# A change to a kernel

A Trainium2 kernel in Tile. Each change is traced through the code before it is run; then its result is given, and at the end why.

## The inputs

From the reference program:

~~~python
D_MODEL = 2048
BATCH = 1
SEQ = 256
DEPTH = 1
CONV_WIDTH = D_MODEL // 2
CONV_K = 3
HEAD_DIM = 128
ATTN_WIDTH = D_MODEL // 2
N_HEADS = ATTN_WIDTH // HEAD_DIM
D_FF = 4 * D_MODEL
BLOCK_Q = 128
EPS = 1e-6
SPLIT_SIZES = (CONV_WIDTH, CONV_WIDTH, CONV_WIDTH,
               ATTN_WIDTH, ATTN_WIDTH, ATTN_WIDTH,
               N_HEADS, D_MODEL, D_MODEL)
IN_COLS = sum(SPLIT_SIZES)
SPLIT_POINTS = tuple(int(v) for v in np.cumsum(SPLIT_SIZES)[:-1])
MIX_WIDTH = D_MODEL
ATTN_WIDTH_2 = MIX_WIDTH // 2
ATTN_HEADS = ATTN_WIDTH_2 // HEAD_DIM
POOL_WIDTH = MIX_WIDTH - ATTN_WIDTH_2
POOL_WINDOWS = (2, 4, 8, 16)
POOL_GROUPS = len(POOL_WINDOWS)
POOL_GROUP_WIDTH = POOL_WIDTH // POOL_GROUPS
IN_WIDTH = 3 * ATTN_WIDTH_2 + POOL_WIDTH
MOBA_BLOCK = 256
MOBA_TOPK = 3
Q_CHUNK = 64
REL_BUCKETS = 32
REL_MAX_DIST = 1024
D_FF_2 = 256 * ((8 * D_MODEL // 3 + 255) // 256)
CONV_WIDTH_2 = 3
NEG = -1e30
_drawn_inputs = setup_inputs
def setup_inputs(seed=0):
    out = dict(first_inputs(seed))
    for name, value in second_inputs(seed + 1).items():
        if name != "x":
            out[name + "_2"] = value
    return out
def setup_inputs(seed=0):
    import zlib
    import numpy as np
    out = dict(_drawn_inputs(seed))
    spreads = {}
    factors = {'b_gate': 8.0,
     'g_mlp': 3.001,
     'attn_norm_g_2': 4.535,
     'q_norm_g_2': 8.0,
     'k_norm_g_2': 8.0,
     'ffn_norm_g_2': 4.358,
     'conv_b_2': 8.0}
    for name, (base, spread) in spreads.items():
        noise = np.random.default_rng([zlib.crc32(name.encode()), seed]).standard_normal(out[name].shape)
        drawn = base * np.exp(spread * noise) if base else spread * noise
        out[name] = __import__('jax').numpy.asarray(drawn.astype(out[name].dtype))
    for name, factor in factors.items():
        out[name] = (out[name] * factor).astype(out[name].dtype)
    return out
~~~

## The kernel

This version passes the check below. Parts that the changes do not touch are left out, as marked.

~~~python
import heapq
import math
from contextlib import ExitStack
import numpy as np
import concourse.bass as bass
import concourse.tile as tile
from concourse import mybir
from concourse._compat import with_exitstack
F32 = mybir.dt.float32
F32R = mybir.dt.float32r
AF = mybir.ActivationFunctionType
OP = mybir.AluOpType
AX = mybir.AxisListType
PSUM = bass.MemoryType.PSUM
DRAM = bass.MemoryType.DRAM
P = 128
T = 256
TB = T // P
D = 2048
NH = 8
W1 = 1024
FF1 = 8192
FF2 = 5632
EPS = 1e-6
NEG = -1e30
CW = 512
MAXCOL = 384
C_IDENT, C_TRI, C_MASK, C_OH, C_MG = 0, 128, 256, 384, 768
C_ALL = C_MG + 4 * 384
def shape_constants():
    c = np.zeros((P, C_ALL), np.float32)
    i = np.arange(P)
    c[:, C_IDENT:C_IDENT + P] = np.eye(P)
    c[:, C_TRI:C_TRI + P] = i[:, None] <= i[None, :]
    c[:, C_MASK:C_MASK + P] = np.where(i[None, :] <= i[:, None], 0.0, NEG)
    n = np.maximum(np.arange(T), 16).astype(np.float32)
    steps = np.log(n / np.float32(16)) / np.float32(math.log(64)) * np.float32(16)
    bucket = np.where(np.arange(T) < 16, np.arange(T), np.minimum(16 + steps.astype(np.int32), 31))
    for m in range(383):
        dist = 255 - m
        if dist >= 0:
            c[bucket[dist], C_OH + m] = 1.0
        else:
            c[32, C_OH + m] = NEG
    s, t = np.arange(T)[:, None], np.arange(T)[None, :]
    for g, w in enumerate((2, 4, 8, 16)):
        mean = np.where((s <= t) & (s > t - w), 1.0 / np.minimum(t + 1, w), 0.0) - (s == t)
        c[:, C_MG + g * 384:C_MG + g * 384 + 256] = mean[:P]
        c[:, C_MG + g * 384 + 256:C_MG + (g + 1) * 384] = mean[P:, P:]
    return c
@with_exitstack
def tile_two_blocks(
    ctx: ExitStack, tc: tile.TileContext,
    x, g_mix, w_in, b_f, b_gate, conv_w, w_conv_out, w_attn_out, w_mix_out, g_mlp, w_ff1, w_ff2,
    g_final, attn_norm_g_2, w_in_2, q_norm_g_2, k_norm_g_2, rel_bias_2, pool_w_2, pool_scale_2,
    w_out_2, ffn_norm_g_2, w_up_2, conv_w_2, conv_b_2, w_down_2, cst, out,
):
    nc = tc.nc
    V, S, TE = nc.vector, nc.scalar, nc.tensor
    def pool(name, bufs, space=None):
        kw = {"space": space} if space else {}
        return ctx.enter_context(tc.tile_pool(name=name, bufs=bufs, **kw))
    const = pool("const", 1)
    raw_p = pool("raw", 4)
    wh_p = pool("wh", 4)
    wl_p = pool("wl", 4)
    k_p = pool("kk", 11)
    z_p = pool("z", 4)
    s_p = pool("s", 2)
    pt_p = pool("pt", 3)
    bg_p = pool("bg", 2)
    st_p = pool("st", 4)
    dr_p = pool("dr", 1, DRAM)
    acc_p = pool("acc", 2, PSUM)
    tr_p = pool("tr", 4, PSUM)
    ctx.enter_context(tc.manual_schedule())
    tasks, seq, now, ready = [], [0], [0], set()
# ... lines 78 to 83 stand in the diff
        ready.update(keys)
    def run_due(most=2):
        while tasks and most and tasks[0][0] <= now[0]:
            run_one()
            most -= 1
    def need(key):
        while key not in ready:
            run_one()
    xs = [const.tile([P, TB, CW], F32, name=f"x{n}") for n in range(4)]
    xr = x[0].rearrange("(b p) d -> p b d", p=P)
    cc = const.tile([P, 384], F32, name="cc")
    gm_rows = const.tile([16, P], F32, name="gm_rows")
    nc.scalar.dma_start(cc, cst[:, 0:384])
    nc.sync.dma_start(xs[0], xr[:, :, 0:CW])
    nc.scalar.dma_start(gm_rows, g_mix[0].rearrange("(b c) -> b c", c=P))
    ident = cc[:, C_IDENT:C_IDENT + P]
    tri = cc[:, C_TRI:C_TRI + P]
    mask = cc[:, C_MASK:C_MASK + P]
    chunks, before = [], {}
    def add_chunk(w, row0s, c0, ncol, acts, evac):
        chunks.append((w, row0s, c0, ncol, acts, evac))
    K = {}
    def kt_tile(key):
        K[key] = k_p.tile([P, 2, 4, T], F32R, tag="k", name="k_" + key.replace(" ", "_"))
        return K[key]
# ... lines 109 to 146 stand in the diff
            S.activation(junk, xs[n][:, tb, :], AF.Square, accum_out=part[:, tb, n:n + 1])
    def rstd_of(part, name):
        tot = st_p.tile([P, 2], F32, tag="tot", name="tot")
        V.tensor_reduce(tot, part, AX.X, OP.add)
        y = const.tile([P, 2], F32, name=name)
        rstd(y, tot, D, 2)
        return y
    def part_tile(name):
        return const.tile([P, TB, 4], F32, name=name)
    R = {}
# ... lines 157 to 164 stand in the diff
        TE.transpose(p[:, 0, 0:16], gm_rows, ident[0:16, 0:16])
        V.tensor_copy(gm, p[:, 0, 0:16])
    vcol = const.tile([P, 10, 16], F32, name="vcol")
    VEC = {"g_mlp": 0, "g_final": 1, "attn_g": 2, "ffn_g": 3, "cw0": 4, "cw1": 5, "cw2": 6, "ps": 7, "qn": 8, "kn": 9}
    def col(name, i):
        return vcol[:, VEC[name], i:i + 1]
    ccol = const.tile([P, 4, 88], F32, name="ccol")
    gfa = const.tile([P, 16], F32, name="gfa")
    bfb = const.tile([P, NH], F32, name="bfb")
    def load_vectors():
        rows = k_p.tile([16, 10, P], F32, tag="k", name="vrows")
        V.memset(rows, 0.0)
        for name, ap in (("g_mlp", g_mlp), ("g_final", g_final), ("attn_g", attn_norm_g_2), ("ffn_g", ffn_norm_g_2)):
            ap = ap if name == "g_final" else ap[0]
            nc.gpsimd.dma_start(rows[:, VEC[name], :], ap.rearrange("(b c) -> b c", c=P))
        nc.gpsimd.dma_start(rows[0:8, 4:7, :], conv_w[0].rearrange("j (b c) -> b j c", c=P))
        nc.gpsimd.dma_start(rows[0:8, 7, :], pool_scale_2[0].rearrange("(b c) -> b c", c=P))
        nc.gpsimd.dma_start(rows[0:1, 8, :], q_norm_g_2)
        nc.gpsimd.dma_start(rows[0:1, 9, :], k_norm_g_2)
        nc.gpsimd.dma_start(bfb, bass.AP(tensor=b_f.tensor, offset=b_f.offset, ap=[[0, P], [1, NH]]))
        def task():
            p = tr_p.tile([P, 512], F32, tag="tr", name="p_v")
            for i in range(10):
                TE.transpose(p[:, i * 16:(i + 1) * 16], rows[:, i, :], ident[0:16, 0:16])
            V.tensor_copy(vcol, p[:, 0:160].rearrange("p (a b) -> p a b", b=16))
            V.tensor_scalar(vcol[:, VEC["qn"], 0:1], vcol[:, VEC["qn"], 0:1], P ** -0.5, None, op0=OP.mult)
            V.tensor_tensor(out=gfa, in0=vcol[:, VEC["g_final"], :], in1=vcol[:, VEC["attn_g"], :], op=OP.mult)
        later(8, task, "vcol")
    def load_conv_vectors():
        rows = z_p.tile([88, 4, P], F32, tag="z", name="crows")
        nc.gpsimd.dma_start(rows[:, 0:3, :], conv_w_2[0].rearrange("j (b c) -> b j c", c=P))
        nc.gpsimd.dma_start(rows[:, 3, :], conv_b_2[0].rearrange("(b c) -> b c", c=P))
        def task():
            p = tr_p.tile([P, 512], F32, tag="tr", name="p_v")
            for i in range(4):
                TE.transpose(p[:, i * 88:(i + 1) * 88], rows[:, i, :], ident[0:88, 0:88])
# ... lines 201 to 258 stand in the diff
    lf = const.tile([P, TB, NH], F32, name="lf")
    def evac_v(i):
        def evac(acc):
            if i == 0:
                AT[1, "v"] = k_p.tile([P, TB, W1], F32, tag="k", name="k_v")
            v = AT[1, "v"]
            c0, c1 = i * 344, min(i * 344 + 344, W1)
            for tb in range(TB):
                S.activation(v[:, tb, c0:c1], acc[:, tb, 0:c1 - c0], AF.Copy, scale=R["r1"][:, tb:tb + 1])
            if i == 2:
                forget(acc[:, :, 336:344])
        return evac
    def forget(lg):
        a = st_p.tile([P, TB, NH], F32, tag="lfa", name="lfa")
        for tb in range(TB):
            V.scalar_tensor_tensor(out=lf[:, tb, :], in0=lg[:, tb, :], scalar=R["r1"][:, tb:tb + 1], in1=bfb,
                                   op0=OP.mult, op1=OP.add)
        m = st_p.tile([P, TB, NH], F32, tag="lfm", name="lfm")
        V.tensor_scalar(m, lf, 0.0, None, op0=OP.min)
        V.scalar_tensor_tensor(out=a, in0=m, scalar=2.0, in1=lf, op0=OP.mult, op1=OP.subtract)
        S.activation(a, a, AF.Exp)
        S.activation(a, a, AF.Ln, bias=1.0)
        V.tensor_tensor(out=lf, in0=m, in1=a, op=OP.subtract)
        later(3, cumulated)
    def cumulated():
        p = tr_p.tile([P, 512], F32, tag="tr", name="p_c")
        ones = const.tile([P, P], F32, name="ones")
        V.memset(ones, 1.0)
        TE.matmul(p[:, 0:8], tri, lf[:, 0, :], start=True, stop=True)
        TE.matmul(p[:, 8:16], ones, lf[:, 0, :], start=True, stop=False)
        TE.matmul(p[:, 8:16], tri, lf[:, 1, :], start=False, stop=True)
        c = const.tile([P, TB, NH], F32, name="c")
        V.tensor_copy(c, p[:, 0:16].rearrange("p (a b) -> p a b", b=NH))
        AT["c"] = c
        q = tr_p.tile([P, 512], F32, tag="tr", name="p_c")
        TE.matmul(q[0:8, 0:P], lf[:, 0, :], tri, start=True, stop=True)
        TE.matmul(q[0:8, P:T], lf[:, 0, :], ones, start=True, stop=False)
        TE.matmul(q[0:8, P:T], lf[:, 1, :], tri, start=False, stop=True)
        cn = s_p.tile([NH, T], F32, tag="s", name="cn")
        S.mul(cn, q[0:8, 0:T], -1.0)
        cd = dr_p.tile([NH, T], F32, name="cd")
        nc.gpsimd.dma_start(cd, cn)
        for half in range(2):
            nb = k_p.tile([P, 4, MAXCOL], F32, tag="k", name="k_nb")
            o = cd.offset + half * 4 * T
            nc.gpsimd.dma_start(nb[:, :, 0:P], bass.AP(tensor=cd.tensor, offset=o, ap=[[0, P], [T, 4], [1, P]]))
            nc.gpsimd.dma_start(nb[:, :, P:MAXCOL], bass.AP(tensor=cd.tensor, offset=o, ap=[[0, P], [T, 4], [1, T]]))
            for c0 in (0, T):
                V.tensor_tensor(out=nb[:, :, c0:c0 + P], in0=nb[:, :, c0:c0 + P],
                                in1=mask[:, None, :].to_broadcast([P, 4, P]), op=OP.add)
            AT[1, "nb", half] = nb
    def evac_scaled(rname, then, mult=None):
        def evac(acc):
            z = z_p.tile([P, TB, CW], F32, tag="z", name="z")
            for tb in range(TB):
                S.activation(z[:, tb, :], acc[:, tb, :], AF.Copy, scale=R[rname][:, tb:tb + 1])
            then(z)
        return evac
    def q1_done(half):
        def then(z):
            transposed(z, qk_use(1, half, 0), 2)
        return then
    def k1_done(half):
        def then(z):
# ... lines 323 to 330 stand in the diff
        def evac(acc):
            z = CV["cc", half]
            for tb in range(TB):
                V.scalar_tensor_tensor(out=z[:, tb, :], in0=acc[:, tb, :], scalar=R["r1"][:, tb:tb + 1],
                                       in1=z[:, tb, :], op0=OP.mult, op1=OP.mult)
# ... lines 336 to 364 stand in the diff
    def bcast_row(ap1d, c0, n):
        t = bg_p.tile([P, CW], F32, tag="bg", name="bg")
        nc.gpsimd.dma_start(t[:, 0:n], bass.AP(tensor=ap1d.tensor, offset=ap1d.offset + c0, ap=[[0, P], [1, n]]))
        return t
    def evac_gate(which, n):
        def evac(acc):
            z = z_p.tile([P, TB, CW], F32, tag="z", name="z_g")
            b = GT.pop(("b", which, n))
            for tb in range(TB):
                V.scalar_tensor_tensor(out=z[:, tb, :], in0=acc[:, tb, :], scalar=R["r1"][:, tb:tb + 1], in1=b,
                                       op0=OP.mult, op1=OP.add)
            S.activation(z, z, AF.Sigmoid)
            GT[which, n] = z
        return evac
    def evac_co(n):
        def evac(acc):
            z = GT["c", n]
            V.tensor_tensor(out=z, in0=z, in1=acc, op=OP.mult)
        return evac
    def evac_ao(n):
        def evac(acc):
# ... lines 386 to 392 stand in the diff
            V.tensor_tensor(out=xs[n], in0=xs[n], in1=acc, op=OP.add)
            if then:
                then(n)
        return evac
    def next_acts(name, gfn, part, rname):
        def then(n):
            if n == 0:
                need("vcol")
            to_acts(name, n, gfn(), 2)
            squares(part, n)
            if n == 3:
                R[rname] = rstd_of(part, rname)
        return then
    def evac_ff(key):
        def evac(acc):
# ... lines 408 to 415 stand in the diff
        to_acts("i", n, gfa, 2)
        squares(part2, n)
        if n == 3:
            R["rf"] = rstd_of(part2, "rf")
            for m in range(4):
                later(5 + m, lambda m=m: final_norm(m))
    def final_norm(m):
        b = bcast_row(g_final, m * CW, CW)
        for tb in range(TB):
            V.scalar_tensor_tensor(out=xs[m][:, tb, :], in0=xs[m][:, tb, :], scalar=R["rf"][:, tb:tb + 1], in1=b,
                                   op0=OP.mult, op1=OP.mult)
        squares(part3, m)
        if m == 3:
            y = rstd_of(part3, "r3")
            V.tensor_tensor(out=y, in0=y, in1=R["rf"], op=OP.mult)
# ... lines 431 to 459 stand in the diff
        nc.gpsimd.dma_start(oh, cst[0:33, C_OH:C_OH + 384])
        rb = const.tile([33, NH], F32, name="rb")
        V.memset(rb[32:33, :], 1.0)
        nc.gpsimd.dma_start(rb[0:32, :], rel_bias_2.rearrange("h b -> b h"))
        def task():
            p = tr_p.tile([P, 512], F32, tag="tr", name="p_b")
            TE.matmul(p[0:8, 0:384], rb, oh, start=True, stop=True)
            e = s_p.tile([NH, 384], F32, tag="s", name="e")
            V.tensor_copy(e, p[0:8, 0:384])
            ed = dr_p.tile([NH, P * CW], F32, name="ed")
            nc.gpsimd.dma_start(bass.AP(tensor=ed.tensor, offset=ed.offset, ap=[[P * CW, NH], [CW + 1, P], [1, 383]]),
                                e[:, None, 0:383].to_broadcast([NH, P, 383]))
            AT["ed"] = ed
        later(8, task, "ed")
    def rel_bias_tiles():
        ed = AT["ed"]
        for half in range(2):
            nb = k_p.tile([P, 4, MAXCOL], F32, tag="k", name="k_nb")
            o = ed.offset + half * 4 * P * CW + 127
            for c0, o, n in ((0, o + P, P), (P, o, T)):
                nc.gpsimd.dma_start(nb[:, :, c0:c0 + n],
                                    bass.AP(tensor=ed.tensor, offset=o, ap=[[CW, P], [P * CW, 4], [1, n]]))
            AT[2, "nb", half] = nb
    def v2_done(half):
        def evac(acc):
            need("r3")
            if half == 0:
                AT[2, "v"] = k_p.tile([P, TB, W1], F32, tag="k", name="k_v")
            v = AT[2, "v"]
            for tb in range(TB):
                S.activation(v[:, tb, half * CW:(half + 1) * CW], acc[:, tb, :], AF.Copy, scale=R["r3"][:, tb:tb + 1])
        return evac
    PW = {}
    def load_pool(half):
        raw = raw_p.tile([P, 2, 2, T], F32, tag="raw", name="raw_pw")
        nc.sync.dma_start(raw, pool_w_2[0, 2 * half:2 * half + 2].rearrange("g (k p) c -> p g k c", p=P))
        mg = z_p.tile([P, 2, 384], F32, tag="z", name="mg")
        c0 = C_MG + 2 * half * 384
        nc.gpsimd.dma_start(mg, cst[:, c0:c0 + 768].rearrange("p (g c) -> p g c", c=384))
        PW["mg"], PW["raw"] = mg, raw
    def p2_done(half):
        def then(z):
            mg, raw = PW["mg"], PW["raw"]
            def mix(gg):
                p = tr_p.tile([P, 2, T], F32, tag="tr", name="p_t")
                for j in range(2):
# ... lines 506 to 518 stand in the diff
                        n = 0
                        for kt in range(2):
                            for a, b in ((wh, 0), (wh, 1), (wl, 0)):
                                TE.matmul(p[:, co, :], a[:, gg, kt, co * P:(co + 1) * P], k[:, b, 2 * gg + kt, :],
# ... lines 523 to 532 stand in the diff
        def then(z):
# ... lines 534 to 550 stand in the diff
        return then
    G4 = [0, 512, 1024, 1536]
    wi = w_in[0]
    for i in range(3):
        add_chunk(wi, G4, 5120 + i * 344, 344, hT("h"), evac_v(i))
    for half in range(2):
        add_chunk(wi, G4, 3072 + half * CW, CW, hT("h"), evac_scaled("r1q", q1_done(half)))
        add_chunk(wi, G4, 4096 + half * CW, CW, hT("h"), evac_scaled("r1", k1_done(half)))
    for half in range(2):
        def keep_cc(z, half=half):
            CV["cc", half] = z
        add_chunk(wi, G4, 1024 + half * CW, CW, hT("h"), evac_scaled("r1", keep_cc))
        add_chunk(wi, G4, 2048 + half * CW, CW, hT("h"), evac_u(half))
        add_chunk(wi, G4, half * CW, CW, hT("h"), evac_scaled("r1", cb_done(half)))
    def load_bias(which, n):
        GT["b", which, n] = bcast_row(b_gate[0], (0 if which == "c" else D) + n * CW, CW)
    for n in range(4):
        before[len(chunks)] = lambda n=n: load_bias("c", n)
        add_chunk(wi, G4, 6152 + n * CW, CW, hT("h"), evac_gate("c", n))
        before[len(chunks)] = lambda n=n: load_bias("a", n)
        add_chunk(wi, G4, 8200 + n * CW, CW, hT("h"), evac_gate("a", n))
        add_chunk(w_conv_out[0], G4[:2], n * CW, CW, ["cy0", "cy1"], evac_co(n))
        add_chunk(w_attn_out[0], G4[:2], n * CW, CW, ["1a0", "1a1"], evac_ao(n))
    part1 = part_tile("part1")
    before[len(chunks)] = load_conv_vectors
    for n in range(4):
        add_chunk(w_mix_out[0], G4, n * CW, CW, hT("mg"),
                  evac_add(n, next_acts("f", lambda: vcol[:, VEC["g_mlp"], :], part1, "r2")))
    for blk in range(4):
        for i in range(4):
            j = 4 * blk + i
            add_chunk(w_ff1[0], G4, j * CW, CW, hT("f"), evac_ff(f"u{j}"))
        for n in range(4):
            add_chunk(w_ff2[0], [(4 * blk + i) * CW for i in range(4)], n * CW, CW, [f"u{4 * blk + i}" for i in range(4)],
                      evac_add(n, close_block if blk == 3 else None))
    wi2 = w_in_2[0]
    for half in range(2):
        if half == 0:
            before[len(chunks) + 1] = lambda: (need("r3"), need("ed"))
        add_chunk(wi2, G4, 2 * W1 + half * CW, CW, hT("i"), v2_done(half))
    for half in range(2):
        add_chunk(wi2, G4, half * CW, CW, hT("i"), evac_scaled("r3", q2_done(half)))
        add_chunk(wi2, G4, W1 + half * CW, CW, hT("i"), evac_scaled("r3", k2_done(half)))
    for half in range(2):
        before[len(chunks)] = lambda half=half: load_pool(half)
        add_chunk(wi2, G4, 3 * W1 + half * CW, CW, hT("i"), evac_scaled("r3", p2_done(half)))
    part4 = part_tile("part4")
    for n in range(4):
        add_chunk(w_out_2[0], [1024, 1536, 0, 512], n * CW, CW, ["m0", "m1", "2a0", "2a1"],
                  evac_add(n, next_acts("g", lambda: vcol[:, VEC["ffn_g"], :], part4, "r4")))
    outr = out[0].rearrange("(b p) d -> p b d", p=P)
    def store(n):
        nc.sync.dma_start(outr[:, :, n * CW:(n + 1) * CW], xs[n])
    j = 0
    for cnt in (4, 4, 3):
        js = list(range(j, j + cnt))
        j += cnt
        for jj in js:
            add_chunk(w_up_2[0], G4, jj * CW, CW, hT("g"), evac_scaled("r4", evac_up("g", jj, f"d{jj}")))
            add_chunk(w_up_2[0], G4, FF2 + jj * CW, CW, hT("g"), evac_scaled("r4", evac_up("v", jj, f"d{jj}")))
        for n in range(4):
            add_chunk(w_down_2[0], [jj * CW for jj in js], n * CW, CW, [f"d{jj}" for jj in js],
                      evac_add(n, store if j == 11 else None))
    wtiles = []
    for ci, (w, rows, c0, ncol, acts, evac) in enumerate(chunks):
        for gi, r0 in enumerate(rows):
            wtiles.append((ci, w, r0, c0, ncol, acts[gi], gi == 0, gi == len(rows) - 1, evac))
    units = [(ti, u) for ti in range(len(wtiles)) for u in range(2)]
    raws, split = {}, {}
    AHEAD, SPLIT_AHEAD = 4, 3
    def fetch(ti):
        _, w, r0, c0, ncol, *_ = wtiles[ti]
        raw = raw_p.tile([P, 4, CW], F32, tag="raw", name="raw")
        nc.sync.dma_start(raw[:, :, 0:ncol], w[r0:r0 + CW, c0:c0 + ncol].rearrange("(k p) c -> p k c", p=P))
        raws[ti] = raw
    def split_unit(ui):
        ti, u = units[ui]
        ncol = wtiles[ti][4]
        raw = raws[ti][:, 2 * u:2 * u + 2, 0:ncol]
        wh = wh_p.tile([P, 2, CW], F32R, tag="wh", name="wh")
        wl = wl_p.tile([P, 2, CW], F32R, tag="wl", name="wl")
        S.copy(wh[:, :, 0:ncol], raw)
        V.tensor_tensor(out=wl[:, :, 0:ncol], in0=raw, in1=wh[:, :, 0:ncol].bitcast(F32), op=OP.subtract)
        split[ui] = (wh, wl)
# ... lines 635 to 637 left out
    for n in range(1, 4):
        nc.sync.dma_start(xs[n], xr[:, :, n * CW:(n + 1) * CW])
# ... lines 640 to 644 left out
    need("h0 3")
# ... lines 646 to 649 left out
    V.tensor_scalar(r1q, R["r1"], P ** -0.5, None, op0=OP.mult)
# ... lines 651 to 656 left out
    for ui, (ti, u) in enumerate(units):
        ci, w, r0, c0, ncol, act, first, last, evac = wtiles[ti]
# ... lines 659 to 662 left out
        if first and u == 0:
            acc = acc_p.tile([P, TB, CW], F32, tag="acc", name="acc")
            if ci in before:
                before[ci]()
        wh, wl = split.pop(ui)
        for kk in range(2):
            kt = 2 * u + kk
            need(f"{act} {kt}")
            k = K[act]
            for tb in range(TB):
                xh, xl = (k[:, i, kt, tb * P:(tb + 1) * P] for i in range(2))
                o = acc[:, tb, 0:ncol]
                st, sp = first and kt == 0, last and kt == 3
                TE.matmul(o, xh, wh[:, kk, 0:ncol], start=st, stop=False)
                TE.matmul(o, xh, wl[:, kk, 0:ncol], start=False, stop=False)
                TE.matmul(o, xl, wh[:, kk, 0:ncol], start=False, stop=sp)
            now[0] += 1
            if not (last and kt == 3):
                run_due()
        if last and u == 1:
            evac(acc)
            run_due()
# ... lines 685 to 687 left out
def kernel(**inputs):
# ... lines 689 to 697 left out
    args.append(nc.dram_tensor("out_0_dram", (1, T, D), F32, kind="ExternalOutput").ap())
# ... lines 699 to 702 left out
~~~

## The check

Each version is built for the chip and then run in the instruction-level simulator with its race detector on. The run must end, and the outputs must be finite and agree with the reference within bounds. A version can fail by a data race, a semaphore race, a deadlock, NaN or inf, wrong values, a read of memory that it has not written, or a refusal by the build. The simulator fills memory that was never written with NaN and refuses most reads of bytes that still belong to an earlier tile. Tile gives a tile its slot at its first write; tiles of one tag take their slots in the order in which the code first writes them, while other ready work may be reordered; a deadlock over slots is found when the kernel is built.

## Change 1, to the kernel above

~~~diff
--- before.py
+++ after.py
@@ -78,6 +78,9 @@
     def later(delay, fn, *keys):
         seq[0] += 1
         heapq.heappush(tasks, (now[0] + delay, seq[0], fn, keys))
+    def chain(delay, stages, *keys, gap=1):
+        for i, fn in enumerate(stages):
+            later(delay + i * gap, fn, *(keys if i == len(stages) - 1 else ()))
     def run_one():
         _, _, fn, keys = heapq.heappop(tasks)
         fn()
@@ -109,38 +112,49 @@
     def split_out(key, j, n, p, scales=None):
         if key not in K:
             kt_tile(key)
-        k = K[key]
-        if scales is None:
-            S.copy(k[:, 0, j:j + n, :], p)
-            V.tensor_tensor(out=k[:, 1, j:j + n, :], in0=p, in1=k[:, 0, j:j + n, :].bitcast(F32), op=OP.subtract)
-            return
-        for i in range(n):
-            S.activation(k[:, 0, j + i, :], p[:, i, :], AF.Copy, scale=scales[i])
-            V.scalar_tensor_tensor(out=k[:, 1, j + i, :], in0=p[:, i, :], scalar=scales[i],
-                                   in1=k[:, 0, j + i, :].bitcast(F32), op0=OP.mult, op1=OP.subtract)
-    def transposed(z, use, delay, keys=(), gap=1):
-        def task(b):
+        hi, lo = (K[key][:, h, j:j + n, :] for h in range(2))
+        def to_hi():
+            if scales is None:
+                S.copy(hi, p)
+            else:
+                for i in range(n):
+                    S.activation(hi[:, i, :], p[:, i, :], AF.Copy, scale=scales[i])
+        def to_lo():
+            if scales is None:
+                V.tensor_tensor(out=lo, in0=p, in1=hi.bitcast(F32), op=OP.subtract)
+            else:
+                for i in range(n):
+                    V.scalar_tensor_tensor(out=lo[:, i, :], in0=p[:, i, :], scalar=scales[i],
+                                           in1=hi[:, i, :].bitcast(F32), op0=OP.mult, op1=OP.subtract)
+        return [to_hi, to_lo]
+    def transposed(z, use, delay, keys=(), gap=1, lag=1, step=1):
+        def task(b, mine):
             p = tr_p.tile([P, 2, T], F32, tag="tr", name="p_t")
             for j in range(2):
                 for tb in range(TB):
                     TE.transpose(p[:, j, tb * P:(tb + 1) * P], z[:, tb, (2 * b + j) * P:(2 * b + j + 1) * P], ident)
-            use(b, p)
+            chain(lag, use(b, p), *mine, gap=step)
         for b in range(2):
-            mine = [k for i, k in enumerate(keys) if i // 2 == b]
-            later(delay + gap * b, lambda b=b: task(b), *mine)
+            later(delay + gap * b, lambda b=b: task(b, keys[2 * b:2 * b + 2]))
     def group_keys(key):
         return [f"{key} {j}" for j in range(4)]
     ehalf = const.tile([P, 8], F32, name="ehalf")
     V.memset(ehalf, -0.5)
-    def rstd(y, total, width, n):
+    def rstd(*a):
+        for step in rstd_steps(*a):
+            step()
+    def rstd_steps(y, total, width, n):
         v = st_p.tile([P, 8], F32, tag="sv", name="sv")[:, :n]
         t = st_p.tile([P, 8], F32, tag="stt", name="stt")[:, :n]
-        V.tensor_scalar(v, total, 1.0 / width, EPS, op0=OP.mult, op1=OP.add)
-        nc.gpsimd.tensor_tensor(out=y, in0=v, in1=ehalf[:, :n], op=OP.pow)
-        V.tensor_tensor(out=t, in0=y, in1=y, op=OP.mult)
-        V.tensor_tensor(out=t, in0=t, in1=v, op=OP.mult)
-        V.tensor_scalar(t, t, -0.5, 1.5, op0=OP.mult, op1=OP.add)
-        V.tensor_tensor(out=y, in0=y, in1=t, op=OP.mult)
+        def first():
+            V.tensor_scalar(v, total, 1.0 / width, EPS, op0=OP.mult, op1=OP.add)
+            nc.gpsimd.tensor_tensor(out=y, in0=v, in1=ehalf[:, :n], op=OP.pow)
+        def newton():
+            V.tensor_tensor(out=t, in0=y, in1=y, op=OP.mult)
+            V.tensor_tensor(out=t, in0=t, in1=v, op=OP.mult)
+            V.tensor_scalar(t, t, -0.5, 1.5, op0=OP.mult, op1=OP.add)
+            V.tensor_tensor(out=y, in0=y, in1=t, op=OP.mult)
+        return first, newton
     def squares(part, n):
         for tb in range(TB):
             junk = s_p.tile([P, CW], F32, tag="junk", name="junk", bufs=1)
@@ -157,8 +171,8 @@
     def to_acts(name, n, gcol, delay):
         key = f"{name}{n}"
         def use(b, p):
-            split_out(key, 2 * b, 2, p, [gcol[:, 4 * n + 2 * b + i:4 * n + 2 * b + i + 1] for i in range(2)])
-        transposed(xs[n], use, delay, group_keys(key))
+            return split_out(key, 2 * b, 2, p, [gcol[:, 4 * n + 2 * b + i:4 * n + 2 * b + i + 1] for i in range(2)])
+        transposed(xs[n], use, delay, group_keys(key), lag=0, step=0)
     gm = const.tile([P, 16], F32, name="gm")
     def gm_cols():
         p = tr_p.tile([P, 2, T], F32, tag="tr", name="p_t")
@@ -201,58 +215,58 @@
             V.tensor_copy(ccol, p[:, 0:352].rearrange("p (a b) -> p a b", b=88))
         later(8, task, "ccol")
     AT = {}
-    def head_scores(blk, h, key):
+    def head_task(blk, h, delay):
         half, hh = divmod(h, 4)
-        qk = AT[blk, "qk", half]
-        nb = AT[blk, "nb", half]
-        s = s_p.tile([P, CW], F32, tag="s", name="s_att")[:, 0:MAXCOL]
-        p = tr_p.tile([P, 512], F32, tag="tr", name="p_s")
-        TE.matmul(p[:, 0:P], qk[:, 0, hh, 0:P], qk[:, 1, hh, 0:P], start=True, stop=True)
-        TE.matmul(p[:, P:3 * P], qk[:, 0, hh, P:T], qk[:, 1, hh, :], start=True, stop=True)
-        if blk == 1:
-            c = AT["c"]
-            V.scalar_tensor_tensor(out=s[:, 0:P], in0=p[:, 0:P], scalar=c[:, 0, h:h + 1], in1=nb[:, hh, 0:P],
-                                   op0=OP.add, op1=OP.add)
-            V.scalar_tensor_tensor(out=s[:, P:], in0=p[:, P:MAXCOL], scalar=c[:, 1, h:h + 1], in1=nb[:, hh, P:],
-                                   op0=OP.add, op1=OP.add)
-        else:
-            V.tensor_tensor(out=s, in0=p[:, 0:MAXCOL], in1=nb[:, hh, :], op=OP.add)
-        st = st_p.tile([P, 6], F32, tag="sm", name="sm")
         cols = (slice(0, P), slice(P, MAXCOL))
-        for i in range(2):
-            V.tensor_reduce(st[:, i:i + 1], s[:, cols[i]], AX.X, OP.max, negate=True)
-        for i in range(2):
-            S.activation(s[:, cols[i]], s[:, cols[i]], AF.Exp, bias=st[:, i:i + 1], accum_out=st[:, 2 + i:3 + i])
-        V.reciprocal(st[:, 4:6], st[:, 2:4])
-        for i in range(2):
-            V.tensor_scalar(s[:, cols[i]], s[:, cols[i]], st[:, 4 + i:5 + i], None, op0=OP.mult)
+        t = {}
+        def scores():
+            qk = AT[blk, "qk", half]
+            p = t["p"] = tr_p.tile([P, 512], F32, tag="tr", name="p_s")
+            TE.matmul(p[:, 0:P], qk[:, 0, hh, 0:P], qk[:, 1, hh, 0:P], start=True, stop=True)
+            TE.matmul(p[:, P:3 * P], qk[:, 0, hh, P:T], qk[:, 1, hh, :], start=True, stop=True)
+        def biased():
+            nb, p = AT[blk, "nb", half], t["p"]
+            s = t["s"] = s_p.tile([P, CW], F32, tag="s", name="s_att")[:, 0:MAXCOL]
+            st = t["st"] = st_p.tile([P, 6], F32, tag="sm", name="sm")
+            if blk == 1:
+                for i in range(2):
+                    V.scalar_tensor_tensor(out=s[:, cols[i]], in0=p[:, cols[i]], scalar=AT["c"][:, i, h:h + 1],
+                                           in1=nb[:, hh, cols[i]], op0=OP.add, op1=OP.add)
+            else:
+                V.tensor_tensor(out=s, in0=p[:, 0:MAXCOL], in1=nb[:, hh, :], op=OP.add)
+            for i in range(2):
+                V.tensor_reduce(st[:, i:i + 1], s[:, cols[i]], AX.X, OP.max, negate=True)
+        def exps():
+            s, st = t["s"], t["st"]
+            for i in range(2):
+                S.activation(s[:, cols[i]], s[:, cols[i]], AF.Exp, bias=st[:, i:i + 1], accum_out=st[:, 2 + i:3 + i])
+        def normal():
+            s, st = t["s"], t["st"]
+            V.reciprocal(st[:, 4:6], st[:, 2:4])
+            for i in range(2):
+                V.tensor_scalar(s[:, cols[i]], s[:, cols[i]], st[:, 4 + i:5 + i], None, op0=OP.mult)
         def turn():
-            p = tr_p.tile([P, 512], F32, tag="tr", name="p_p")
+            p = t["p"] = tr_p.tile([P, 512], F32, tag="tr", name="p_p")
             for i in range(3):
-                TE.transpose(p[:, i * P:(i + 1) * P], s[:, i * P:(i + 1) * P], ident)
-            pt = pt_p.tile([P, MAXCOL], F32, tag="pt", name="pt")
-            S.copy(pt, p[:, 0:MAXCOL])
-            AT[blk, "pt", h] = pt
-        later(4, turn, key)
-    def head_values(blk, h):
-        need(f"{blk}pt{h}")
-        half, hh = divmod(h, 4)
-        v, pt = AT[blk, "v"], AT[blk, "pt", h]
-        p = tr_p.tile([P, 2, T], F32, tag="tr", name="p_t")
-        TE.matmul(p[:, 0, :], v[:, 0, h * P:(h + 1) * P], pt[:, 0:T], start=True, stop=False)
-        TE.matmul(p[:, 0, P:T], v[:, 1, h * P:(h + 1) * P], pt[:, T:MAXCOL], start=False, stop=True)
-        split_out(f"{blk}a{half}", hh, 1, p[:, 0:1, :])
-    def head_task(blk, h, delay):
-        later(delay, lambda: head_scores(blk, h, f"{blk}pt{h}"))
+                TE.transpose(p[:, i * P:(i + 1) * P], t["s"][:, i * P:(i + 1) * P], ident)
+        def keep():
+            t["pt"] = pt_p.tile([P, MAXCOL], F32, tag="pt", name="pt")
+            S.copy(t["pt"], t["p"][:, 0:MAXCOL])
+        def values():
+            v, pt = AT[blk, "v"], t["pt"]
+            p = tr_p.tile([P, 2, T], F32, tag="tr", name="p_t")
+            TE.matmul(p[:, 0, :], v[:, 0, h * P:(h + 1) * P], pt[:, 0:T], start=True, stop=False)
+            TE.matmul(p[:, 0, P:T], v[:, 1, h * P:(h + 1) * P], pt[:, T:MAXCOL], start=False, stop=True)
+            chain(1, split_out(f"{blk}a{half}", hh, 1, p[:, 0:1, :]), f"{blk}a{half} {hh}")
+        chain(delay, [scores, biased, exps, normal, turn, keep, values])
     def qk_use(blk, half, which, scale=None):
         def use(b, p):
             if (blk, "qk", half) not in AT:
                 AT[blk, "qk", half] = k_p.tile([P, 2, 4, T], F32, tag="k", name="k_qk")
             o = AT[blk, "qk", half][:, which, 2 * b:2 * b + 2, :]
             if scale is None:
-                S.copy(o, p)
-            else:
-                S.activation(o, p, AF.Copy, scale=scale)
+                return [lambda: S.copy(o, p)]
+            return [lambda: S.activation(o, p, AF.Copy, scale=scale)]
         return use
     hT = lambda name: [f"{name}{n}" for n in range(4)]
     part0 = part_tile("part0")
@@ -323,8 +337,7 @@
             transposed(z, qk_use(1, half, 1), 2)
             for i in range(4):
                 h = 4 * half + i
-                head_task(1, h, 5 + 7 * i)
-                later(5 + 7 * i + 6, lambda h=h: head_values(1, h), f"1a{half} {i}")
+                head_task(1, h, 6 + 6 * i)
         return then
     CV = {}
     def evac_u(half):
@@ -336,29 +349,27 @@
             cv = z_p.tile([P, 4, T], F32, tag="z", name="z_cv")
             CV["y", half] = cv
             def use(b, p):
-                for j in range(2):
-                    i = 2 * b + j
-                    ch = half * 4 + i
-                    conv3(cv[:, i, :], p[:, j, :], [col(f"cw{t}", ch) for t in range(3)], 0.0)
+                c0 = half * 4 + 2 * b
+                return conv3(cv[:, 2 * b:2 * b + 2, :], p, lambda i, t: col(f"cw{t}", c0 + i), lambda i: 0.0)
             transposed(z, use, 2)
         return evac
     def conv3(o, u, w, bias):
-        S.activation(o, u, AF.Identity, bias=bias, scale=w[2])
-        V.scalar_tensor_tensor(out=o[:, 1:T], in0=u[:, 0:T - 1], scalar=w[1], in1=o[:, 1:T], op0=OP.mult, op1=OP.add)
-        V.scalar_tensor_tensor(out=o[:, 2:T], in0=u[:, 0:T - 2], scalar=w[0], in1=o[:, 2:T], op0=OP.mult, op1=OP.add)
-    def split_sb(key, j, n, a):
-        if key not in K:
-            kt_tile(key)
-        k = K[key]
-        S.copy(k[:, 0, j:j + n, :], a)
-        V.tensor_tensor(out=k[:, 1, j:j + n, :], in0=a, in1=k[:, 0, j:j + n, :].bitcast(F32), op=OP.subtract)
+        def last():
+            for i in range(2):
+                S.activation(o[:, i, :], u[:, i, :], AF.Identity, bias=bias(i), scale=w(i, 2))
+        def before():
+            for i in range(2):
+                for d in (1, 2):
+                    V.scalar_tensor_tensor(out=o[:, i, d:T], in0=u[:, i, 0:T - d], scalar=w(i, 2 - d), in1=o[:, i, d:T],
+                                           op0=OP.mult, op1=OP.add)
+        return [last, before]
     def cb_done(half):
         def then(z):
             cv = CV["y", half]
             def use(b, p):
                 a = cv[:, 2 * b:2 * b + 2, :]
-                V.tensor_tensor(out=a, in0=a, in1=p, op=OP.mult)
-                split_sb(f"cy{half}", 2 * b, 2, a)
+                return [lambda: V.tensor_tensor(out=a, in0=a, in1=p, op=OP.mult),
+                        *split_out(f"cy{half}", 2 * b, 2, a)]
             transposed(z, use, 2, group_keys(f"cy{half}"))
         return then
     GT = {}
@@ -386,7 +397,7 @@
             z, za = GT.pop(("c", n)), GT.pop(("a", n))
             V.tensor_tensor(out=za, in0=za, in1=acc, op=OP.mult)
             V.tensor_tensor(out=z, in0=z, in1=za, op=OP.add)
-            transposed(z, lambda b, p: split_out(f"mg{n}", 2 * b, 2, p), 2, group_keys(f"mg{n}"))
+            transposed(z, lambda b, p: split_out(f"mg{n}", 2 * b, 2, p), 3, group_keys(f"mg{n}"))
         return evac
     def evac_add(n, then=None):
         def evac(acc):
@@ -408,8 +419,8 @@
             z = z_p.tile([P, TB, CW], F32, tag="z", name="z_f")
             for tb in range(TB):
                 S.activation(z[:, tb, :], acc[:, tb, :], AF.Relu, scale=R["r2"][:, tb:tb + 1])
-            V.tensor_tensor(out=z, in0=z, in1=z, op=OP.mult)
-            transposed(z, lambda b, p: split_out(key, 2 * b, 2, p), 2, group_keys(key))
+            later(0, lambda: V.tensor_tensor(out=z, in0=z, in1=z, op=OP.mult))
+            transposed(z, lambda b, p: split_out(key, 2 * b, 2, p), 3, group_keys(key))
         return evac
     part2, part3 = part_tile("part2"), part_tile("part3")
     def close_block(n):
@@ -431,29 +442,35 @@
             R["r3"] = y
             ready.add("r3")
     def headnorm(z):
-        sq = z_p.tile([P, TB, CW], F32, tag="z", name="z_sq")
-        V.tensor_tensor(out=sq, in0=z, in1=z, op=OP.mult)
-        tot = st_p.tile([P, 8], F32, tag="hn", name="hn")
-        y = st_p.tile([P, 8], F32, tag="hy", name="hy")
-        V.tensor_reduce(tot, sq.rearrange("p b (h d) -> p (b h) d", d=P), AX.X, OP.add)
-        rstd(y, tot, P, 8)
-        zz = z.rearrange("p b (h d) -> p (b h) d", d=P)
-        V.tensor_tensor(out=zz, in0=zz, in1=y[:, :, None].to_broadcast([P, 8, P]), op=OP.mult)
+        t = {}
+        def square():
+            t["sq"] = z_p.tile([P, TB, CW], F32, tag="z", name="z_sq")
+            S.activation(t["sq"], z, AF.Square)
+        def total():
+            t["tot"] = st_p.tile([P, 8], F32, tag="hn", name="hn")
+            V.tensor_reduce(t["tot"], t["sq"].rearrange("p b (h d) -> p (b h) d", d=P), AX.X, OP.add)
+            t["y"] = st_p.tile([P, 8], F32, tag="hy", name="hy")
+            t["newton"] = rstd_steps(t["y"], t["tot"], P, 8)
+            t["newton"][0]()
+        def scaled():
+            t["newton"][1]()
+            zz = z.rearrange("p b (h d) -> p (b h) d", d=P)
+            V.tensor_tensor(out=zz, in0=zz, in1=t["y"][:, :, None].to_broadcast([P, 8, P]), op=OP.mult)
+        return [square, total, scaled]
     def q2_done(half):
         def then(z):
-            headnorm(z)
-            transposed(z, qk_use(2, half, 0, col("qn", 0)), 4)
+            chain(0, headnorm(z), gap=2)
+            transposed(z, qk_use(2, half, 0, col("qn", 0)), 6)
         return then
     def k2_done(half):
         def then(z):
-            headnorm(z)
-            transposed(z, qk_use(2, half, 1, col("kn", 0)), 4)
+            chain(0, headnorm(z), gap=2)
+            transposed(z, qk_use(2, half, 1, col("kn", 0)), 6)
             if half == 0:
                 rel_bias_tiles()
             for i in range(4):
                 h = 4 * half + i
-                head_task(2, h, 7 + 7 * i)
-                later(7 + 7 * i + 6, lambda h=h: head_values(2, h), f"2a{half} {i}")
+                head_task(2, h, 11 + 5 * i)
         return then
     def rel_bias_rows():
         oh = s_p.tile([33, 384], F32, tag="s", name="oh")
@@ -506,13 +523,15 @@
                     c0 = (2 * gg + j) * P
                     TE.matmul(p[:, j, :], z[:, 0, c0:c0 + P], mg[:, gg, 0:T], start=True, stop=False)
                     TE.matmul(p[:, j, P:T], z[:, 1, c0:c0 + P], mg[:, gg, T:MAXCOL], start=False, stop=True)
-                split_out(f"m{half}", 2 * gg, 2, p)
-            def project():
+                chain(1, split_out(f"m{half}", 2 * gg, 2, p))
+            def weights():
                 pw = k_p.tile([P, 2, 2, 2, T], F32R, tag="k", name="k_pw")
                 wh, wl = pw[:, 0], pw[:, 1]
                 S.copy(wh, raw)
                 V.tensor_tensor(out=wl, in0=raw, in1=wh.bitcast(F32), op=OP.subtract)
-                k = K[f"m{half}"]
+                PW["h"], PW["l"] = wh, wl
+            def project():
+                k, wh, wl = K[f"m{half}"], PW["h"], PW["l"]
                 for gg in range(2):
                     p = tr_p.tile([P, 2, T], F32, tag="tr", name="p_t")
                     for co in range(2):
@@ -523,10 +542,12 @@
                                           start=(n == 0), stop=(n == 5))
                                 n += 1
                     g = 2 * half + gg
-                    split_out(f"m{half}", 2 * gg, 2, p, [col("ps", 2 * g + i) for i in range(2)])
+                    chain(1, split_out(f"m{half}", 2 * gg, 2, p, [col("ps", 2 * g + i) for i in range(2)]),
+                          *group_keys(f"m{half}")[2 * gg:2 * gg + 2])
+            later(1, weights)
             for gg in range(2):
                 later(2 + gg, lambda gg=gg: mix(gg))
-            later(5, project, *group_keys(f"m{half}"))
+            later(6, project)
         return then
     FU = {}
     def evac_up(which, j, key):
@@ -534,17 +555,16 @@
             cv = z_p.tile([P, 4, T], F32, tag="z", name="z_cv")
             def use(b, p):
                 a = cv[:, 2 * b:2 * b + 2, :]
-                for i in range(2):
-                    ch = (0 if which == "g" else 44) + 4 * j + 2 * b + i
-                    conv3(a[:, i, :], p[:, i, :], [ccol[:, t, ch:ch + 1] for t in range(3)], ccol[:, 3, ch:ch + 1])
-                if which == "g":
-                    sg = s_p.tile([P, 2, T], F32, tag="s", name="sg")
-                    S.activation(sg, a, AF.Sigmoid)
-                    V.tensor_tensor(out=a, in0=a, in1=sg, op=OP.mult)
-                else:
+                c0 = (0 if which == "g" else 44) + 4 * j + 2 * b
+                steps = conv3(a, p, lambda i, t: ccol[:, t, c0 + i:c0 + i + 1], lambda i: ccol[:, 3, c0 + i:c0 + i + 1])
+                if which == "v":
                     g = FU["g", j][:, 2 * b:2 * b + 2, :]
-                    V.tensor_tensor(out=a, in0=a, in1=g, op=OP.mult)
-                    split_sb(key, 2 * b, 2, a)
+                    return steps + [lambda: V.tensor_tensor(out=a, in0=a, in1=g, op=OP.mult), *split_out(key, 2 * b, 2, a)]
+                t = {}
+                def sigmoid():
+                    t["s"] = s_p.tile([P, 2, T], F32, tag="s", name="sg")
+                    S.activation(t["s"], a, AF.Sigmoid)
+                return steps + [sigmoid, lambda: V.tensor_tensor(out=a, in0=a, in1=t["s"], op=OP.mult)]
             if which == "g":
                 FU["g", j] = cv
             transposed(z, use, 2, group_keys(key) if which == "v" else (), gap=2)
~~~

### Trace

1. The hunks, in order.
- `chain` pushes stages at `delay + i*gap`; only the last carries the keys.
- `split_out` now returns `[to_hi, to_lo]` on K tiles (tag "k", 11 slots). `transposed` chains what `use` returns at `lag`, keeping its "tr" PSUM tile (4 slots) alive across tasks.
- `rstd` is split into `rstd_steps`.
- `to_acts` uses `lag=0, step=0`.
- `head_task` becomes seven stages holding "tr", "s" (2), "sm" (4) and "pt" (3) tiles.
- `qk_use` returns its copy; `k1_done` spaces heads at `6 + 6 * i`.
- `conv3`, `cb_done`, `evac_u`, `evac_ao` and `evac_ff` become staged.
- `headnorm` becomes three stages; q2/k2 transposes go to +6, block-2 heads to `11 + 5 * i`.
- `p2_done`: weights +1, mix +2 and +3, `project` +6; `mix` chains its split.
- `evac_up` becomes staged.

2. Dispatch rule. `later` pushes `(now[0] + delay, seq[0], fn, keys)`, so equal due times run by push order. `run_due(most=2)` runs at most two tasks per tick, and each 4-row chunk makes 16 ticks. A nested `chain` is timed from the moment its parent actually runs. Can a fixed-time consumer therefore overtake a chained producer whose parent was late? Each such pair needs checking.

3. `k1_done`: transposes at +2 and +3, `qk_use` copies one tick after each, first `scores` at +6. `need` is not a hazard, since a task run early pushes its stages at the smaller `now`. For half 0 little else is queued. For half 1, at +32 relative to half 0, head 3 has only its last `to_lo` left (scores 24, values 30, splits 31 and 32). The copies land at about 3 and 4, before 6. Closed by `head_task(1, h, 6 + 6 * i)`.

4. `headnorm` in block 2: stages at 0, 2, 4 and transposes at 6, 7 are pushed from one time base, so due order keeps them in sequence. `square` writes `sq` before `total` reads it; `newton` reads `v`, written by `first`. For half 1, let T be the time of `k2_done(1)`. Head 3 of half 0 has `values` due at T+0. Some backlog came from `q2_done(1)` at T-16; run by hand, the q copies finish at T-5 and T-3. At T the queue holds the head-2 splits, head 3's keep and values, and `square`. Two per tick clear this by about T+4. Transposes run at T+6 and T+7, copies at T+7 and T+8, and scores start at T+11. This place is clean.

5. `p2_done(0)` runs at T+16. Write h0..h3 for heads 4..7, with scores at 11+5i and values at 17+5i. `project` is due at 22 and reads `k[:, b, 2 * gg + kt, :]` for `(wh, 0), (wh, 1), (wl, 0)`, so both hi and lo halves of all four columns. They come from `chain(1, split_out(f"m{half}", 2 * gg, 2, p))`, which has no key, and `project` contains no `need`. Without load the last write is at 3+2 = 5 after the evac, against 6. Does the load leave that one tick?

6. By hand, offsets from T, two tasks per tick. Through tick 15 at most one head stage is due per tick, so nothing is held over.
- 16: h0 keep, h1 scores.
- 17: h0 values (splits due 18, 19), h1 biased. Weights is left.
- 18: weights, h1 exps. mix0 and h0 hi are left.
- 19: mix0 (hi due 20, lo due 21), h0 hi. Left: h1 normal, mix1, h0 lo.
- 20: h1 normal, mix1. mix1's chain is pushed now: hi due 21, lo due 22.
- 21: h0 lo, h1 turn.
- 22: mix0 hi (due 20), h1 keep (due 21).
- 23: h2 scores, mix0 lo (both due 21).
- 24: mix1 hi (due 21), h1 values (due 22).
- Left with due 22, by push order: h2 biased (pushed at T), project (pushed at T+16), mix1 lo (pushed at T+20).
- 25: h2 biased, project.
- 26: mix1 lo.

7. So `project` is emitted before mix1's `to_lo`. In its gg=1 pass, the matmul with `b = 1` reads `k[:, 1, 2 + kt, :]`, columns 2 and 3 of the lo half of `K["m0"]`. The only earlier writes to that tile are mix0 hi, mix0 lo and mix1 hi. The tile is fresh from tag "k", whose 11 slots have passed through many earlier activations, so those bytes are another tile's or never written. Tile derives dependencies from emission order, and no earlier write to these columns exists to wait for.

8. Could something run the missing stage first? The act needs of that chunk are `hT("i")` keys, ready since `v2_done`. `need("m0 0")` comes only with `w_out_2`, one chunk after the second pool chunk. The elided lines 659–662 of the unit loop cannot be judged, but nothing printed there drains tasks. The old code had `split_out` run inside `mix`, so a late mix could not leave a gap.

9. PSUM slots at the same spot: at tick 25 the unreleased "tr" tiles are mix1's p and h1 values' p, plus the two `project` p tiles, four in all. Scores' p is finished by `biased` in the same tick. Four slots suffice, so no slot deadlock comes from this spot.

10. Remaining places, briefly. `PW["h"]` is set at tick 18, before tick 25. In `evac_ff`, `later(0, ...)` squares z before the transposes at +3. `conv3` for `evac_u` finishes within its 16-tick chunk, before `cb_done` reads `cv`. In `headnorm`, `S.activation(t["sq"], z, AF.Square)` is a legal SBUF to SBUF ScalarE operation. `split_out` on the SBUF operand `a` gives VectorE two SBUF inputs that both start at partition 0, the same quadrant, which is the placement the Trainium skill's VectorE page advises.

11. Weighing: the early read follows from printed due times and push order, so it holds on every schedule. Stale bytes would be refused at the read, before any NaN could reach an output. The forecast is a failure in the first pool projection, by a read of the unwritten lo half of `K["m0"]`; NaN is the second candidate.

Verdict before the run: it reads memory that it has not written, or goes out of bounds (chance of passing: 6 in 100).

### Result

The version read memory that it had not written, or went out of bounds.

~~~text
RuntimeError: Attempt to read data for sbuf tensor k_m0_11016 (id: 1623) accessed memory that's potentially conflicting with
  - k_f3_4902 (line 110, id: 721)
~~~

## Trying a fix

Steps 5 to 7 found this fault: the message's `k_m0_11016` is `K["m0"]`, whose unwritten columns still conflict with the earlier activation tile `k_f3_4902`. `project` needs an explicit wait for both mix splits, because moving its due time would leave the order dependent on backlog.

~~~diff
--- before.py
+++ after.py
@@ -524,5 +524,5 @@
                     TE.matmul(p[:, j, :], z[:, 0, c0:c0 + P], mg[:, gg, 0:T], start=True, stop=False)
                     TE.matmul(p[:, j, P:T], z[:, 1, c0:c0 + P], mg[:, gg, T:MAXCOL], start=False, stop=True)
-                chain(1, split_out(f"m{half}", 2 * gg, 2, p))
+                chain(1, split_out(f"m{half}", 2 * gg, 2, p), f"mix{half} {gg}")
             def weights():
                 pw = k_p.tile([P, 2, 2, 2, T], F32R, tag="k", name="k_pw")
@@ -532,4 +532,6 @@
                 PW["h"], PW["l"] = wh, wl
             def project():
+                for gg in range(2):
+                    need(f"mix{half} {gg}")
                 k, wh, wl = K[f"m{half}"], PW["h"], PW["l"]
                 for gg in range(2):
~~~

Each new key becomes ready only after its `to_lo` is emitted, so both halves are written before any projection matmul, in either pool half. At the failing place `need` pulls forward only mix1's `to_lo`. Waiting before the two `project` tiles are taken keeps the "tr" count at four or less by hand. The remaining risk is a fault in `w_out_2` or the staged `evac_up`, which the first run may not have reached. Chance of passing: 88 in 100.

The patched version passed the check.

The pass confirms that the patch cures the fault: both mix splits now precede `project` in each pool half, though the patched version was not run on a chip. The stages stay split; under backlog, `need` gives up some of their spacing by running queued tasks early. `cb_done` reading `cv` and the "v" pass of `evac_up` reading `FU["g", j]` still rest on due times alone; keys with a `need` on them would guard them, but this run shows no fault.

## Why change 1 failed

The deciding rule, a refused read of bytes that still belong to an earlier tile, is the check's and shows in the message. Before the change, `mix` called `split_out` directly, which issued both halves before the task ended, so a late `mix` still wrote everything ahead of `project`. A chip would be harmed too: by the code nothing writes those bytes first, so stale values enter the products (not run).

The trace in hindsight. The forecast was right, and by the real cause. Steps 6 and 7 decided it: the tick table puts `project` at 25 and mix1's `to_lo` at 26, and a recount gives the same order. Step 4's copies at T-5 and T-3 recount too.

Step 8 flagged the left-out start of the unit loop; the message fits its reading that nothing there runs the missing stage. Step 9's slot count agrees with a build that reported no deadlock. Step 10 is brief on `conv3` and does not trace `evac_up`. The first run stopped before `evac_up`; the patched version ran through it and passed.

To carry over. When work done inside one task is split into stages pushed from the moment that task runs, recount the queue under backlog for every consumer that keeps a fixed due time, ties by push order included, unless the consumer waits with `need` on a key that the last stage makes ready.
